# A change to a kernel

A Trainium2 kernel in raw Bass. Each change is traced through the code before it is run; then its result is given, and at the end why.

## The inputs

From the reference program:

~~~python
D_MODEL = 1024
BATCH = 1
SEQ = 256
DEPTH = 2
N_MIXERS = 3
GDN_DK = 128
GDN_DV = 128
GDN_HEADS = D_MODEL // GDN_DK
GDN_CONV = 4
GDN_CHUNK = 64
GDN_QK = GDN_HEADS * GDN_DK
GDN_V = GDN_HEADS * GDN_DV
GDN_IN = 2 * GDN_QK + 2 * GDN_V + 2 * GDN_HEADS
MOBA_DH = 128
MOBA_HEADS = D_MODEL // MOBA_DH
MOBA_BLOCK = 256
MOBA_TOPK = 3
MOBA_QBLOCK = 16
ROPE_THETA = 500000.0
ROPE_DIMS = MOBA_DH // 4
RET_DK = 256
RET_DV = 512
RET_HEADS = D_MODEL // RET_DK
RET_CHUNK = 128
XPOS_BASE = 10000.0
D_FF = ((8 * D_MODEL + 3 * 256 - 1) // (3 * 256)) * 256
DEEPNORM_ALPHA = (2 * DEPTH) ** 0.25
DEEPNORM_BETA = (8 * DEPTH) ** -0.25
LN_EPS = 1e-5
NORM_EPS = 1e-6
NEG_INF = -1e30
F32 = jnp.float32
DEPTH_2 = 1
GRID_W = 64
CTX_LEN = 256
FF_HALF = 2816
F_GROUPS = 4
F_GROUP_DIM = 128
F_WIDTH = F_GROUPS * F_GROUP_DIM
M_HEADS = 4
M_HEAD_DIM = 256
M_WIDTH = M_HEADS * M_HEAD_DIM
CONV_K = 3
CHUNK = 128
N_ADA = 9
EPS = 1e-6
COL_F = 0
COL_Q = COL_F + F_WIDTH
def setup_inputs(seed=0):
    out = dict(first_inputs(seed))
    for name, value in second_inputs(seed + 1).items():
        if name != "x":
            out[name + "_2"] = value
    return out
def setup_inputs(seed=0):
    import zlib
    import numpy as np
    out = dict(_drawn_inputs(seed))
    spreads = {}
    factors = {'a_norm_g': 21.558, 'conv_b_2': 40.029, 'head_g_2': 4.151}
    for name, (base, spread) in spreads.items():
        noise = np.random.default_rng([zlib.crc32(name.encode()), seed]).standard_normal(out[name].shape)
        drawn = base * np.exp(spread * noise) if base else spread * noise
        out[name] = jnp.asarray(drawn.astype(out[name].dtype))
    for name, factor in factors.items():
        out[name] = (out[name] * factor).astype(out[name].dtype)
    return out
~~~

## The kernel

This version passes the check below. Parts that the changes do not touch are left out, as marked.

~~~python
from contextlib import ExitStack
import numpy as np
import concourse.bass as bass
from concourse import mybir
F32 = mybir.dt.float32
F32R = mybir.dt.float32r
ALU = mybir.AluOpType
ACT = mybir.ActivationFunctionType
AX = mybir.AxisListType.X
P = 128
T = 256
TT = T // P
D = 1024
KD = D // P
# ... lines 15 to 19 left out
CC = 256
# ... lines 21 to 23 left out
M_HEADS = 4
MD = 256
# ... lines 26 to 28 left out
TAKES_OVER = {
    "gate_diag": ("diag_a", 4), "gate_row": ("diag_b", 4),
# ... lines 31 to 39 stand in the diff
    "cell": ("g_hi", 4), "kw": ("g_lo", 4), "ones_col": ("o_ps", 4), "cell_ps": ("osq", 4),
    "w_diff": ("osum", 4), "s_t": ("omean", 4), "cm_ps": ("orn", 4), "hden": ("clev", 24),
    "nq": ("norms", 2), "hneg": ("squares", 8),
# ... lines 43 to 48 left out
COL_F, COL_Q, COL_K, COL_V, COL_O, COL_GATES = 0, 512, 1536, 2560, 3584, 4608
COL_BR = COL_GATES + 4 * M_HEADS
# ... lines 51 to 57 left out
def shape_tables():
# ... lines 59 to 71 left out
    rope = np.stack([np.cos(ang), np.sin(ang)], 1).reshape(TT, P, 2, half)
# ... lines 73 to 79 stand in the diff
    table = np.zeros((P, N_TABLE), np.float32)
    for name, (at, width) in TABLES.items():
# ... lines 82 to 88 left out
    def __init__(self, name, n, kind, src, k=KD, evicted=None, own=None):
        self.name, self.n, self.kind, self.src, self.k = name, n, kind, src, k
        self.evicted, self.own = evicted, own
        self.cut, self.bank, self.last_in, self.before = [0] * n, [0] * n, [None] * n, 0
def walk(q, body, only=None):
# ... lines 94 to 98 left out
def build(nc, A, out):
# ... lines 100 to 106 left out
    ah = sb("ah", [P, KD, T], F32R)
    al = sb("al", [P, KD, T], F32R)
    x0 = sb("x0", [P, TT, D])
# ... lines 110 to 121 left out
    def at(name, kb, shape, dt=F32):
        size = int(np.prod(shape[1:])) * 4
        assert kb * 1024 + size <= ARENA * 1024, name
        return nc.alloc_sbuf_tensor_at(name, shape, dt, offset=base + int(kb * 1024))
    g_raw = at("g_raw", 51, [P, KD, 16])
    def tab(name, *dims):
        off, width = TABLES[name]
        ap = table[:, off:off + width]
        return ap.rearrange("p (a b) -> p a b", a=dims[0]) if dims else ap
    xn = at("xn", 66, [P, TT, D])
    tadd = at("tadd", 74, [P, 2, 512])
    ps = [ctx.enter_context(nc.psum_tensor(f"ps{n}", [P, 512], F32)) for n in range(8)]
    def bank(n, a):
        return ps[n][:, :].rearrange("p (a b) -> p a b", a=a)
    taken_cols = [0]
    def sm(width):
        a = small[:, taken_cols[0]:taken_cols[0] + width]
        taken_cols[0] += width
        assert taken_cols[0] <= N_SMALL
        return a
    sems = {}
    def S(name, value=None):
        old, ended = TAKES_OVER.get(name, (name, 0))
        if old not in sems:
            sems[old] = ctx.enter_context(nc.semaphore(old))
        return sems[old] if value is None else (sems[old], value + ended)
# ... lines 148 to 192 left out
    segs = {}
# ... lines 194 to 222 left out
        segs[q.name] = q
# ... lines 224 to 250 left out
    def evicted(name, j):
        q = segs[name]
        return S(q.evicted, q.before + j + 1)
# ... lines 254 to 265 left out
    def used(name, j):
        return S("used", segs[name].cut[j] + 1)
# ... lines 268 to 303 left out
    def products(pe, out_ap, pairs):
        last = None
        n = len(pairs)
        for i, (a, b) in enumerate(pairs):
            last = pe.matmul(out_ap, a, b, start=(i == 0), stop=(i == n - 1))
        return last
    def stream_pe(pe, name, xh, xl, more=lambda j: None, turn=None, only=None, ready=lambda j, tt: None):
        q = segs[name]
        def body(j, c, b):
# ... lines 313 to 357 left out
            if turn and j == 0:
# ... lines 359 to 366 left out
                last.then_inc(S("used"), 1)
                more(j)
                return
            for f in range(2):
                pairs = []
# ... lines 372 to 379 left out
                last = products(pe, ps[b][:, f * CC:f * CC + CC], pairs)
            last.then_inc(S("used"), 1)
            more(j)
        walk(q, body, only)
    ident, ones = tab("ident"), tab("ones")
# ... lines 385 to 391 stand in the diff
        [("a_conv", A["a_conv"][0].rearrange("j (r c) -> (j r) c", c=P), 96),
# ... lines 393 to 409 left out
        for name, _, n in members:
# ... lines 411 to 413 left out
    def col(name, i=0, n=1):
        g, r, _ = where[name]
        return cols[:, g, bass.ds(i + r, n)]
    def load_first(act):
        act.dma_start(table[:, 0:P], A["table"][:, 0:P]).then_inc(S("ident_in"), 16)
        for tt in range(TT):
            act.dma_start(x0[:, tt, :], A["x"][0, tt * P:tt * P + P, :]).then_inc(S(f"x_in{tt}"), 16)
    def load_params(act):
        for g, members in enumerate(groups):
            for name, src, n in members:
                r = where[name][1]
# ... lines 425 to 434 stand in the diff
        pe.wait_ge(*S("tables_in", 16))
        pe.wait_ge(*S("params_in", 16 * N_PARAM_DMA))
        for g in range(4):
            n = GROUP_ROWS[g]
            last = pe.transpose(ps[3][:, g * P:g * P + n], prow[0:n, g, :], ident[0:n, 0:n])
# ... lines 440 to 463 left out
        tt, kh = b // 2, b % 2
        return buf[:, 4 * kh:4 * kh + 4, tt * P:tt * P + P]
    def turn_act(act, n, last_of=None):
        for b in range(4):
            if n:
                act.wait_ge(*S("shifted", 4 * (n - 1) + b + 1))
                src = turn_buf(n, b)
            else:
                act.wait_ge(*S("turned", b + 1))
                src = bank(4 + b, 4)
# ... lines 474 to 477 left out
    def turn_buf(n, b):
        buf = turn4[:, b, :] if n in (1, 2, 3, 8) else xn[:, b // 2, 512 * (b % 2):512 * (b % 2) + 512] if n == 7 \
            else tadd[:, b % 2, :]
        return buf.rearrange("p (a b) -> p a b", a=4)
    def turn_dve(dve, n, scale=None):
        deep = 4 if n in (1, 2, 3, 7, 8) else 2
        def lo(b):
# ... lines 485 to 544 left out
        for tt in range(TT):
# ... lines 546 to 552 left out
        for tt in range(TT):
# ... lines 554 to 561 left out
        for tt in range(TT):
# ... lines 563 to 646 left out
    deca = at("deca", 32, [P, 2, HG, P])
# ... lines 648 to 652 left out
    erow = at("erow", 76, [P, HG, P])
# ... lines 654 to 657 left out
    wlev = x1f[:, 0:1024].rearrange("p (g a b) -> p g a b", g=2, a=HG)
    clev = x1f[:, 1024:2048].rearrange("p (g a b) -> p g a b", g=2, a=HG)
    gbf = gb[:, :, :].rearrange("p t d -> p (t d)")
    decl = gbf[:, 1024:2048].rearrange("p (n a b) -> p n a b", n=2, a=HG)
# ... lines 662 to 671 left out
    def heads(g):
        return slice(HG * g, HG * g + HG)
    def over(mask):
        return mask.unsqueeze(1).to_broadcast([P, HG, P])
    def per_head(c):
        return c.unsqueeze(2).to_broadcast([P, HG, P])
# ... lines 678 to 707 stand in the diff
                for tt in range(TT):
                    pe.matmul(ps[7][:, 128 + 16 * tt:136 + 16 * tt], tab("uf"), g_g[:, tt, :],
                              start=True, stop=True)
                    last = pe.matmul(ps[7][:, 136 + 16 * tt:144 + 16 * tt], ones, g_g[:, tt, :],
# ... lines 712 to 723 left out
    def gdn_gates_act(act):
        act.wait_ge(*S("params_in", 16 * N_PARAM_DMA))
        act.activation(g_ea, a_log, ACT.Exp).then_inc(S("exp_a"), 1)
        act.wait_ge(*S("ba", 2))
        act.activation(bexp, ba[:, :, 0:8], ACT.Exp, scale=-1.0).then_inc(S("exp_b"), 1)
        act.activation(g_exp, g_exp, ACT.Exp, scale=-1.0).then_inc(S("exp_s"), 1)
        act.wait_ge(*S("exp_b", 1))
        act.activation(lnb, bexp, ACT.Ln, bias=1.0).then_inc(S("ln_b"), 1)
        act.wait_ge(*S("exp_s", 1))
        act.activation(g_ln, g_exp, ACT.Ln, bias=1.0).then_inc(S("ln_s"), 1)
# ... lines 734 to 736 left out
        dve.tensor_scalar(negr[:, :], tab("uf"), -1.0, float(2 ** 100), ALU.add, ALU.mult)\
# ... lines 738 to 828 left out
        cum, total = g_cum[:, :, 0:8], g_cum[:, :, 8:16]
# ... lines 830 to 850 left out
        tt, g = n // 2, n % 2
# ... lines 852 to 892 left out
        tt, g = n // 2, n % 2
# ... lines 894 to 898 left out
        for sem, full, used_, buf, row in (("decl", "row_b", "low", decl, row_b),
                                           ("deca", "row_am", "att", deca, row_a)):
# ... lines 901 to 906 left out
        tt, g = n // 2, n % 2
# ... lines 908 to 928 left out
        tt, g = n // 2, n % 2
# ... lines 930 to 1105 left out
        tt, g = n // 2, n % 2
# ... lines 1107 to 1110 left out
        tt, g = n // 2, n % 2
# ... lines 1112 to 1184 left out
        for tt in range(TT):
# ... lines 1186 to 1217 left out
        for tt in range(TT):
# ... lines 1219 to 1250 left out
        for tt in range(TT):
# ... lines 1252 to 1292 left out
        for tt in range(TT):
# ... lines 1294 to 1444 left out
    MODS = [(1, 1, 0, 0), (1, 4, 3, 2), (0, 1, 0, 0), (0, 4, 3, 2), (0, 7, 6, 4)]
# ... lines 1446 to 1498 left out
        dst = ada[:, 8 * part:8 * part + 8, :].rearrange("p (i f) w -> p f i w", f=2)
        bias = col("b_ada", 8 * part, 8).rearrange("p (i f) -> p f i", f=2)
        src = ada_bank(part)[:, 256:512].rearrange("p (f i w) -> p f i w", f=2, i=4)[:, :, :, 0:2]
# ... lines 1502 to 1505 left out
        for i, (w, scale, _, g) in enumerate(MODS):
# ... lines 1507 to 1521 left out
        w, _, shift, _ = MODS[i]
# ... lines 1523 to 1525 left out
        buf = g_diag[:, :] if n < 2 else xn[:, 0, :]
# ... lines 1527 to 1570 left out
        for tt in range(TT):
# ... lines 1572 to 1581 left out
                pool.tensor_tensor(x[:, tt, :], x[:, tt, :], xn[:, tt, :], ALU.add).then_inc(S("res"), 1)
    def res_dve(dve, n, x=None):
        dve.wait_ge(*S("gate_row", 2 * n + 2))
        for tt in range(TT):
# ... lines 1586 to 1598 left out
                dve.tensor_tensor(x[:, tt, :], x[:, tt, :], xn[:, tt, :], ALU.add).then_inc(S("res"), 1)
    def rms_act(act, n, x, sem, count, step=1):
        if n == 0:
            act.wait_ge(*S("ln_done", 6))
            act.wait_ge(*S("turned", 16))
        for tt in range(TT):
            act.wait_ge(*S(sem, count + step * tt))
            act.activation(xn[:, tt, :], x[:, tt, :], ACT.Square, accum_out=rms_ss[:, tt:tt + 1])\
               .then_inc(S("rms_sq"), 1)
    def rms_pool(pool, n):
        for tt in range(TT):
            c = rms_ss[:, tt:tt + 1]
            pool.wait_ge(*S("rms_sq", 2 * n + tt + 1))
            pool.tensor_scalar(c, c, 1.0 / D, EPS, ALU.mult, ALU.add).then_inc(S("rms_mean"), 1)
            pool.wait_ge(*S("rms_mean", 2 * n + tt + 1))
            pool.tensor_tensor(c, c, half_neg[:, 0:1], ALU.pow).then_inc(S("rms_rn"), 1)
    def rms_dve(dve, n, x):
        for tt in range(TT):
            dve.wait_ge(*S("rms_rn", 2 * n + tt + 1))
            dve.tensor_scalar(xn[:, tt, :], x[:, tt, :], rms_ss[:, tt:tt + 1], None, ALU.mult)\
               .then_inc(S("rows_ready"), 1)
    def ffn_banks(tt, h):
        return ps[4 + 2 * tt + h][:, :]
    NH, W1 = M_HEADS, MD + 1
    kt = at("kt", 0, [P, KD, T])
    k_tok = at("k_tok", 8, [P, TT, D])
    v_aug = at("v_aug", 16, [P, TT, NH, W1])
    qt = at("qt", 25.125, [P, KD, T])
    hsum = at("hsum", 33.125, [P, TT, NH, MD])
    tap_x = at("tap_x", 41.125, [P, RING, 2 * T])
# ... lines 1629 to 1643 stand in the diff
    TAP_COL = {"c_k": 8, "l_k": 8, "l_q": 0}
    def conv_act(act, name, dst, more=lambda j: None):
        q, n = segs[name], CONVS[name]
        def silu(j):
            act.wait_ge(*S("taps3", 6 * (4 * n + j) + 6))
            slot = j % RING
            act.activation(dst[:, 2 * j:2 * j + 2, :].rearrange("p a t -> p (a t)"),
                           tap_y[:, slot, :], ACT.Silu).then_inc(S("conv3"), 1)
        for j in range(q.n):
            c = q.cut[j]
            slot, b = j % RING, q.bank[j]
            act.wait_ge(*S("used", c + 1))
            wait_from(act, *S("taps3", 6 * (4 * n + j - RING) + 6))
            for f in range(2):
                act.activation(tap_x[:, slot, T * f:T * f + T], ps[b][:, T * f:T * f + T],
                               ACT.Identity, bias=col("b_in", IN_COL[name] + 2 * j + f))\
                   .then_inc(S("tap_in" if f == 0 else "taken_a"), 1)
            if j:
                silu(j - 1)
            cut_ahead(act, c)
            more(j)
        silu(q.n - 1)
    def conv_dve(dve, name, more=lambda j: None):
        q, n = segs[name], CONVS[name]
        for j in range(q.n):
            c = q.cut[j]
            slot, i0 = j % RING, 6 * (4 * n + j)
            dve.wait_ge(*evicted(name, j))
            dve.wait_ge(*S("tap_in", 4 * n + j + 1))
            wait_from(dve, *S("conv3", 4 * n + j - RING + 1))
            k = TAP_COL[name] + 2 * j
            x = [tap_x[:, slot, T * f:T * f + T] for f in range(2)]
            y = [tap_y[:, slot, T * f:T * f + T] for f in range(2)]
            for f in range(2):
                dve.tensor_scalar(y[f], x[f], col("conv_w", 16 + k + f), col("conv_b", k + f),
                                  ALU.mult, ALU.add).then_inc(S("taps3"), 1)
            for f in range(2):
                dve.wait_ge(*S("taps3", i0 + f + 1))
                dve.scalar_tensor_tensor(y[f][:, 1:T], x[f][:, 0:T - 1], col("conv_w", k + f),
                                         y[f][:, 1:T], ALU.mult, ALU.add).then_inc(S("taps3"), 1)
            for f in range(2):
                dve.wait_ge(*S("taps3", i0 + f + 3))
                dve.scalar_tensor_tensor(y[f][:, 0:T - 1], x[f][:, 1:T], col("conv_w", 32 + k + f),
                                         y[f][:, 0:T - 1], ALU.mult, ALU.add).then_inc(S("taps3"), 1)
            cut_ahead(dve, c)
            more(j)
    def values_dve(dve, name, more=lambda j: None):
        q = segs[name]
        dve.wait_ge(*S("vrow_in", 16))
        for j in range(q.n):
            c = q.cut[j]
            if j % 2:
                dve.wait_ge(*S("used", c + 1))
                if name == "l_v":
                    dve.wait_ge(*S("cell_ps", 4 * j + 4))
                row = gb[:, 1, 512 * (j // 2):512 * (j // 2) + 512].rearrange("p (a b) -> p a b", a=2)
                for tt in range(TT):
                    dve.tensor_tensor(v_aug[:, tt, j - 1:j + 1, 0:MD], bank(q.bank[j - 1 + tt], 2), row,
                                      ALU.add).then_inc(S("taken_d"), 1)
# ... lines 1703 to 1821 stand in the diff
            if b == 0:
# ... lines 1823 to 1834 left out
    def update_pe(pe, u):
        h = u // 2
# ... lines 1837 to 1844 stand in the diff
            i = 2 * u + tt
            pe.wait_ge(*S("kw", i + 1))
            for kk in range(2):
                last = pe.matmul(ps[4 + 2 * (u % 2) + kk][:, 0:W1], kw[i % 2][:, kk * P:kk * P + P],
                                 v_aug[:, tt, h, :], start=(tt == 0), stop=(tt == 1))
            last.then_inc(S("cell_ps"), 1)
    def update_act(act, u):
        h, d = u // 2, u % 2
# ... lines 1853 to 1863 stand in the diff
        for kk in range(2):
            dve.tensor_copy(cell[:, d, h, kk, :], ps[4 + 2 * (u % 2) + kk][:, 0:W1]).then_inc(S("cell"), 1)
    def piece(t, i):
        return ((0, t, 6), (1, t, 7), (1 - t, 1 - t, 2))[i]
    def mask_dve(dve):
        dve.wait_ge(*S("row_am", 4))
        dve.wait_ge(*S("row_b", 4))
        dve.tensor_scalar(identr[:, :], ident, -1.0, None, ALU.mult).then_inc(S("m_mask"), 1)
    def cm_pe(pe, t):
        tile = slice(t * P, t * P + P)
        pe.wait_ge(*S("m_scan", 4))
        pe.wait_ge(*S("m_mask", 1))
        if t == 0:
            pe.wait_ge(*S("cell", 16))
            pe.wait_ge(*evicted("l_q", 3))
        for i in range(3):
            d, _, b = piece(t, i)
            wait_from(pe, *S("w_exp", 12 * (t - 1) + 4 * i + 4))
            if t and i < 2:
                pe.wait_ge(*S(("nq", "num")[i], 4))
            if i < 2:
# ... lines 1885 to 1897 stand in the diff
        for b, k in ((4, t), (5, 1 - t)):
            for h in range(NH):
                for kk in range(2):
                    last = pe.matmul(bank(b, NH)[:, h, :], kt[:, 2 * h + kk, k * P:k * P + P],
# ... lines 1902 to 1914 stand in the diff
            dve.wait_ge(*S("w_exp", 12 * t + 4 * i + 4))
            dve.scalar_tensor_tensor(s_t(t, i), bank(5 if i == 2 else 4, NH), MD ** -0.5, s_t(t, i),
                                     ALU.mult, ALU.mult).then_inc(S("s_t"), 1)
    def part_banks(h):
        return ((0, 1), (6, 7))[h % 2]
    def part_pe(pe, t, d):
# ... lines 1921 to 1927 stand in the diff
            q_bank, v_bank = part_banks(h)
            wait_from(pe, *S("nq", i - 1))
            if h == 1:
                pe.wait_ge(*S("w_exp", (8, 20, 20, 20)[2 * t + d]))
# ... lines 1932 to 1942 left out
    def part_act(act, t, d):
        for h in range(NH):
# ... lines 1945 to 1951 stand in the diff
        for h in range(NH):
            dve.wait_ge(*S("sv_ps", 4 * s + h + 1))
            dve.wait_ge(*S("nq", 4 * s + h + 1))
# ... lines 1955 to 1961 stand in the diff
        dve.reciprocal(den, den).then_inc(S("hrec"), 1)
# ... lines 1963 to 1984 left out
    def lat_in_act(act, name, j):
        dst = xft if name == "l_f" else sig_o
        c, b = segs[name].cut[j], segs[name].bank[j]
        act.wait_ge(*S("used", c + 1))
        for f in range(2):
            act.activation(dst[:, 2 * j + f, :], ps[b][:, T * f:T * f + T], ACT.Identity,
                           bias=col("b_in", (0 if name == "l_f" else 28) + 2 * j + f))\
               .then_inc(S("sig_first" if f == 0 else "taken_a"), 1)
    def gates_act(act):
# ... lines 1994 to 1996 left out
        for j in range(q.n):
            c = q.cut[j]
            act.wait_ge(*S("used", c + 1))
            for f in range(2):
                act.activation(sig_b[:, 2 * j + f, :], ps[q.bank[j]][:, T * f:T * f + T], ACT.Sigmoid,
                               bias=col("b_br", 2 * j + f))\
# ... lines 2003 to 2135 left out
    def skip_cuts(eng, name, only=None):
# ... lines 2137 to 2139 left out
    def _(sp):
        load_stream(sp)
    @block.tensor
    def _(pe):
# ... lines 2144 to 2166 left out
        ffn_pe(pe, 2, gate=0, down_turn=5)
# ... lines 2168 to 2179 stand in the diff
            if j == 3:
                k_tok_pe(pe, (2, 3))
        stream_pe(pe, "c_v", ah, al, context_rows)
# ... lines 2183 to 2185 left out
        def updates(todo):
# ... lines 2187 to 2200 stand in the diff
        part_pe(pe, 0, 0)
        stream_pe(pe, "l_o", ah, al, only=[0])
# ... lines 2203 to 2210 left out
        pe.wait_ge(*S("w_exp", 24))
# ... lines 2212 to 2218 left out
    def _(act):
# ... lines 2220 to 2249 left out
        def second_rows(e, j):
# ... lines 2251 to 2255 left out
            small_weight_load(e, 1, w_in, COL_GATES)
        ffn_act(act, 2, gate=0, up_work=second_rows, down_work=lambda e: turn_act(e, 5, "up2"))
        res_act(act, segs["down2"])
# ... lines 2259 to 2266 stand in the diff
                cut_ahead(act, c)
            if j == 1:
                m_rows_act(act, 0)
# ... lines 2270 to 2279 left out
        def keys_and_gates(j):
# ... lines 2281 to 2286 stand in the diff
            cut_ahead(act, c)
# ... lines 2288 to 2294 stand in the diff
        lat_in_act(act, "l_f", 1)
# ... lines 2296 to 2319 left out
        for tt in range(TT):
            for h in range(2):
                act.wait_ge(*S("res_half", 2 * tt + h + 1))
                half = slice(512 * h, 512 * h + 512)
                act.dma_start(out[tt * P:tt * P + P, half], x0[:, tt, half]).then_inc(S("out_done"), 16)
# ... lines 2325 to 2333 stand in the diff
        ln_rows(dve, 0)
# ... lines 2335 to 2359 left out
        def second_rows_dve(e, j):
# ... lines 2361 to 2377 stand in the diff
        turn_dve(dve, 7, mod_scale(3))
        update_dve(dve, 0)
        update_dve(dve, 1)
# ... lines 2381 to 2394 stand in the diff
        cut_ahead(dve, segs["l_o"].cut[0])
# ... lines 2396 to 2412 left out
    def _(pool):
# ... lines 2414 to 2434 left out
        res_pool(pool, 0, x1)
# ... lines 2436 to 2441 stand in the diff
        turn_pool(pool, 7, mod_shift(3))
# ... lines 2443 to 2457 left out
    A = {name: nc.dram_tensor("in_" + name, v.shape, F32, kind="ExternalInput").ap()
         for name, v in arrays.items()}
# ... lines 2460 to 2463 left out
~~~

## The check

Each version is built for the chip and then run in the instruction-level simulator with its race detector on. The run must end, and the outputs must be finite and agree with the reference within bounds. A version can fail by a data race, a semaphore race, a deadlock, NaN or inf, wrong values, a read of memory that it has not written, or a refusal by the build. The simulator fills memory that was never written with NaN and refuses most reads of bytes that still belong to an earlier tile.

## Change 1, to the kernel above

~~~diff
--- before.py
+++ after.py
@@ -31,9 +31,9 @@
     "gate_ps": ("qk_ps", 4), "res_scaled": ("vbeta", 4), "res_sq": ("kdg", 4),
     "res_a": ("kv_ps", 4), "res_rn": ("low", 4), "res": ("row_a", 2), "rms_sq": ("row_b", 4),
     "rms_mean": ("att", 4), "rms_rn": ("inv0", 4), "taps3": ("inv0_ps", 4), "conv3": ("invcopy", 4),
-    "m_gate": ("clev0", 4), "m_soft": ("w_ps", 24), "m_log": ("wlev", 24),
-    "m_exp": ("twt_ps", 24), "m_rows_ps": ("invup", 20), "m_rows": ("invtup", 24),
-    "m_first": ("row_am", 4), "m_next": ("decl", 16), "m_scan": ("deca", 16), "m_nlast": ("erow", 2),
+    "m_f": ("clev0", 4), "m_soft": ("w_ps", 24), "m_log": ("wlev", 24),
+    "m_exp": ("twt_ps", 24), "m_r": ("invup", 20), "m_cum": ("invtup", 24),
+    "m_gw": ("row_am", 4), "m_next": ("decl", 16), "m_scan": ("deca", 16), "m_nlast": ("erow", 2),
     "m_ddiff": ("qdec", 2), "m_mt": ("u_ps", 2), "m_dec": ("u", 2), "m_dd": ("s_ps", 2),
     "m_cols_ps": ("st", 2), "m_cols": ("wt_ps", 2), "m_cols0": ("wt", 2), "m_wk": ("v_ps", 2),
     "m_a": ("vnew", 2), "m_em": ("onorm", 4), "k_tok": ("ot_ps", 4), "k_tok_ps": ("gated", 4),
@@ -73,7 +73,7 @@
     t["rope"] = rope.transpose(1, 0, 2, 3).reshape(P, 64)
     sel = np.zeros((P, 4, P))
     for h in range(4):
-        sel[h, h] = 1
+        sel[h, h] = sel[32 + h, h] = 1
     t["sel"] = sel.reshape(P, 4 * P)
     th = 2 * np.pi * (i[:, None] * i[None, :] % P) / P
     t["cd"], t["nsd"] = np.cos(th) / np.sqrt(P), -np.sin(th) / np.sqrt(P)
@@ -385,7 +385,7 @@
     eps_col = sm(1)
     half_neg = sm(32)
     a_log, dt_bias = sm(8), sm(8)
-    gate_bias = sm(16)
+    gate_bias = sm(1)
     two = lambda v, n: v.rearrange("(r c) -> r c", c=P)[0:n]
     b_in = A["b_in_2"][0]
     groups = [
@@ -425,10 +425,18 @@
                 act.dma_start(prow[r:r + n, g, :], src).then_inc(S("params_in"), 16)
         act.dma_start(a_log, A["a_a_log"].broadcast_to([P, 8])).then_inc(S("params_in"), 16)
         act.dma_start(dt_bias, A["a_dt_bias"].broadcast_to([P, 8])).then_inc(S("params_in"), 16)
-        act.dma_start(gate_bias, A["b_in_2"][:, COL_GATES:COL_BR].broadcast_to([P, 16]))\
-           .then_inc(S("params_in"), 16)
+        act.wait_ge(*S("bias_zero", 2))
+        for d in range(2):
+            for c in range(2):
+                row, at_ = 64 * c + 32 * d, COL_GATES + 8 * d + 4 * c
+                act.dma_start(gate_bias[row:row + 4, :],
+                              A["b_in_2"][0, at_:at_ + 4].rearrange("(h o) -> h o", o=1))\
+                   .then_inc(S("params_in"), 16)
         act.dma_start(table[:, P:N_TABLE], A["table"][:, P:N_TABLE]).then_inc(S("tables_in"), 16)
-    N_PARAM_DMA = sum(len(m) for m in groups) + 3
+    N_PARAM_DMA = sum(len(m) for m in groups) + 6
+    def setup_dve(dve):
+        dve.memset(gate_bias[0:64, :], 0.0).then_inc(S("bias_zero"), 1)
+        dve.memset(gate_bias[64:128, :], 64.0).then_inc(S("bias_zero"), 1)
     def setup_pool(pool):
         pool.memset(half_neg, -0.5).then_inc(S("powers"), 1)
     def params_pe(pe):
@@ -678,30 +686,28 @@
     def small_weight_load(act, n, w, off):
         act.dma_start(g_raw[:, :, :], w.rearrange("(k p) n -> p k n", p=P)[:, :, off:off + 16])\
            .then_inc(S("gates_in"), 16)
-    def small_weight_cut(dve, n):
-        dve.wait_ge(*S("gates_in", 16 * (n + 1)))
+    def small_weight_cut(dve):
+        dve.wait_ge(*S("gates_in", 16))
         dve.tensor_copy(swh[:, :, :], g_raw[:, :, :]).then_inc(S("gates_cut"), 1)
-        dve.wait_ge(*S("gates_cut", 2 * n + 1))
+        dve.wait_ge(*S("gates_cut", 1))
         dve.tensor_tensor(swl[:, :, :], g_raw[:, :, :], swh[:, :, :].bitcast(F32), ALU.subtract)\
            .then_inc(S("gates_cut"), 1)
-    def gates_pe(pe, n, out_bank):
-        pe.wait_ge(*S("gates_cut", min(2 * n + 2, 4)))
-        if n == 1:
-            pe.wait_ge(*S("gate_row", 4))
+    def gates_pe(pe):
+        pe.wait_ge(*S("gates_cut", 2))
         for tt in range(TT):
             pairs = []
             c = slice(tt * P, tt * P + P)
             for k in range(KD):
                 pairs += [(ah[:, k, c], swh[:, k, :]), (ah[:, k, c], swl[:, k, :]),
                           (al[:, k, c], swh[:, k, :])]
-            last = products(pe, ps[out_bank][:, 16 * tt:16 * tt + 16], pairs)
+            last = products(pe, ps[7][:, 16 * tt:16 * tt + 16], pairs)
         last.then_inc(S("gates_ps"), 1)
     def gdn_in_pe(pe):
         pe.wait_ge(*S("act_lo", 4))
         def more(j):
             if j == 0:
                 params_pe(pe)
-                gates_pe(pe, 0, 7)
+                gates_pe(pe)
             if j == 2:
                 pe.wait_ge(*S("g", 1))
                 pe.wait_ge(*S("ba", 1))
@@ -1629,15 +1635,15 @@
     tap_y = at("tap_y", 33.125, [P, RING, 2 * T])
     kw = [at(f"kw{i}", (24.0625, 63.25)[i], [P, MD]) for i in range(2)]
     cell = at("cell", 47.125, [P, 2, NH, 2, W1])
-    m_r0, m_cm0, m_a, m_r1, m_s1, m_cm1 = (at(f"m_row{kb}_{i}", kb, [P, 2, T])
-                                           for i, kb in enumerate((74, 76, 39.125, 72, 74, 76)))
+    gwh, gwl = at("gwh", 25.125, [P, KD, P], F32R), at("gwl", 29.125, [P, KD, P], F32R)
+    m_sp, m_s, m_r, m_cm = ([at(f"m_row{n}{kb}", kb, [P, T]) for n, kb in enumerate(kbs)]
+                            for kbs in ((74, 72), (75, 73), (76, 74), (77, 76)))
+    m_a = at("m_a", 77, [P, T])
     w_buf = [at(f"w_buf{kb}", kb, [P, 512]) for kb in (8, 10, 12, 14, 72, 74)]
     m_nq = at("m_nq", 63.25, [P, NH, W1])
-    m_gate = sm(32).rearrange("p (t d c h) -> p t d c h", t=2, d=2, c=2)
-    m_sp, m_mx = (sm(16).rearrange("p (t d h) -> p t d h", t=2, d=2) for _ in range(2))
-    m_state, m_zero, m_nlast = sm(2), sm(2), sm(2)
-    m_wkc = sm(16).rearrange("p (d t h) -> p d t h", d=2, t=2)
-    m_col = sm(48).rearrange("p (d t c h) -> p d t c h", d=2, t=2, c=3)
+    m_state, m_zero, m_nlast = sm(1), sm(1), sm(1)
+    m_wkc = sm(16).rearrange("p (t d h) -> p t d h", t=2, d=2)
+    m_col = sm(48).rearrange("p (c t d h) -> p c t d h", c=3, t=2, d=2)
     m_den = sm(8).rearrange("p (s h) -> p s h", s=2)
     CONVS = {"c_k": 0, "l_k": 1, "l_q": 2}
     IN_COL = {"c_k": 12, "l_k": 12, "l_q": 4}
@@ -1703,119 +1709,115 @@
             if name == "l_v" or j < 3:
                 cut_ahead(dve, c)
             more(j)
-    def m_gates_dve(dve, n):
-        dve.wait_ge(*S("gates_ps", n + 2))
-        flat_g = m_gate.rearrange("p t d c h -> p t (d c h)")
-        dve.tensor_tensor(flat_g, ps[3][:, 0:32].rearrange("p (t c) -> p t c", t=2),
-                          gate_bias.unsqueeze(1).to_broadcast([P, 2, 16]), ALU.add)\
-           .then_inc(S("m_gate"), 1)
-        dve.wait_ge(*S("m_gate", n + 1))
-        f = m_gate[:, :, :, 1, :]
-        dve.tensor_scalar(m_mx, f, -1.0, 0.0, ALU.mult, ALU.max).then_inc(S("m_soft"), 1)
-        dve.tensor_scalar(m_sp, f, -1.0, None, ALU.mult).then_inc(S("m_soft"), 1)
-        dve.wait_ge(*S("m_soft", 4 * n + 2))
-        dve.tensor_tensor(m_sp, m_sp, f, ALU.max).then_inc(S("m_soft"), 1)
+    ROWS = slice(0, 36)
+    DIRS = (slice(0, 32), slice(32, 36))
+    def gate_weights_pool(pool):
+        pool.wait_ge(*used("down3", segs["down3"].n - 1))
+        pool.memset(gwh[:, :, :].bitcast(F32), 0.0).then_inc(S("gw_zero"), 1)
+        pool.memset(gwl[:, :, :].bitcast(F32), 0.0).then_inc(S("gw_zero"), 1)
+    def gate_weights_dve(dve):
+        dve.wait_ge(*S("gates_in", 32))
+        dve.wait_ge(*S("gw_zero", 2))
+        w = g_raw[:, :, :].rearrange("p k (d c h) -> p k d c h", d=2, c=2)
+        hi, lo = (g[:, :, :].rearrange("p k (c d r) -> p k d c r", c=2, d=2) for g in (gwh, gwl))
+        for c in range(2):
+            dve.tensor_copy(hi[:, :, :, c, 0:4], w[:, :, :, c, :]).then_inc(S("m_gw"), 1)
+        for c in range(2):
+            dve.wait_ge(*S("m_gw", c + 1))
+            dve.tensor_tensor(lo[:, :, :, c, 0:4], w[:, :, :, c, :], hi[:, :, :, c, 0:4].bitcast(F32), ALU.subtract)\
+               .then_inc(S("m_gw"), 1)
+    def m_gates_pe(pe, n):
+        pe.wait_ge(*S("m_gw", 4))
+        if n == 0:
+            pe.wait_ge(*S("gate_row", 4))
+        else:
+            pe.wait_ge(*S("m_r", 1))
+        pairs = []
+        for k in range(KD):
+            pairs += [(gwh[:, k, 0:100], ah[:, k, :]), (gwh[:, k, 0:100], al[:, k, :]), (gwl[:, k, 0:100], ah[:, k, :])]
+        products(pe, ps[3][0:100, 0:T], pairs).then_inc(S("gates_ps"), 1)
+    def m_gates_act(act, n):
+        act.wait_ge(*S("gates_ps", n + 2))
+        act.activation(m_sp[n][ROWS, :], ps[3][64:100, 0:T], ACT.Identity, bias=gate_bias[64:100, :])\
+           .then_inc(S("m_f"), 1)
+    def m_size_dve(dve, n):
+        f, least = m_sp[n][ROWS, :], m_s[n][ROWS, :]
+        dve.wait_ge(*S("m_f", n + 1))
+        dve.tensor_scalar(least, f, 0.0, None, ALU.min).then_inc(S("m_soft"), 1)
+        dve.wait_ge(*S("m_soft", 3 * n + 1))
+        dve.scalar_tensor_tensor(f, least, -2.0, f, ALU.mult, ALU.add).then_inc(S("m_soft"), 1)
+    def m_soft_act(act, n):
+        f = m_sp[n][ROWS, :]
+        act.wait_ge(*S("m_soft", 3 * n + 2))
+        act.activation(f, f, ACT.Exp, scale=-1.0).then_inc(S("m_exp"), 1)
+        act.wait_ge(*S("m_exp", n + 1))
+        act.activation(f, f, ACT.Ln, bias=1.0).then_inc(S("m_log"), 1)
+    def along(buf, d):
+        a = buf[DIRS[d], :]
+        return a[:, ::-1] if d else a
+    def m_rows_dve(dve, n):
+        sp, cum, r, cm = m_sp[n], m_s[n], m_r[n], m_cm[n]
+        if n == 0:
+            for buf in (m_zero, m_nlast, m_state):
+                dve.memset(buf[ROWS, :], 0.0).then_inc(S("m_zeros"), 1)
         dve.wait_ge(*S("m_log", n + 1))
-        dve.tensor_tensor(m_sp, m_sp, m_mx, ALU.add).then_inc(S("m_soft"), 1)
-    def m_gates_act(act, n):
-        act.wait_ge(*S("m_soft", 4 * n + 3))
-        act.activation(m_sp, m_sp, ACT.Exp, scale=-1.0).then_inc(S("m_exp"), 1)
-        act.wait_ge(*S("m_exp", n + 1))
-        act.activation(m_sp, m_sp, ACT.Ln, bias=1.0).then_inc(S("m_log"), 1)
-    def front(d):
-        return d
-    def row(buf, d):
-        return buf[0:4, d, :]
-    def m_rows_pe(pe, n):
-        pe.wait_ge(*S("m_soft", 4 * n + 4))
-        if n == 0:
-            pe.wait_ge(*S("res_scaled", 8))
-        else:
-            pe.wait_ge(*S("cell", 16))
+        dve.tensor_tensor(sp[ROWS, :], sp[ROWS, :], cum[ROWS, :], ALU.subtract).then_inc(S("m_soft"), 1)
+        dve.wait_ge(*S("m_soft", 3 * n + 3))
+        dve.wait_ge(*S("m_zeros", 3))
         for d in range(2):
-            u = tab("uf" if d == 0 else "ub")
-            for tt in range(TT):
-                o = ps[4][0:4, T * d + P * tt:T * d + P * tt + P]
-                pe.matmul(o, m_gate[:, tt, d, 0, :], ident, start=(d == tt == 0), stop=False)
-                if tt != front(d):
-                    pe.matmul(o, m_sp[:, front(d), d, :], ones, start=False, stop=False)
-                pe.matmul(o, m_sp[:, tt, d, :], u, start=False, stop=(d == tt == 1))
+            dve.tensor_tensor_scan(along(cum, d), along(sp, d), along(sp, d), m_zero[DIRS[d], :], ALU.add, ALU.max)\
+               .then_inc(S("m_cum"), 1)
+        dve.wait_ge(*S("m_cum", 2 * n + 2))
+        dve.scalar_tensor_tensor(r[ROWS, :], ps[3][ROWS, 0:T], gate_bias[ROWS, :], cum[ROWS, :], ALU.add, ALU.add)\
+           .then_inc(S("m_r"), 1)
+        dve.wait_ge(*S("m_r", n + 1))
+        if n:
+            dve.wait_ge(*S("m_next", 2))
         for d in range(2):
-            u = tab("uf" if d == 0 else "ub")
-            for tt in range(TT):
-                if n == 0:
-                    last = pe.matmul(ps[5][0:4, d:d + 1], m_sp[:, tt, d, :], ones[:, 0:1],
-                                     start=(tt == 0), stop=(tt == 1))
-                else:
-                    o = ps[5][0:4, T * d + P * tt:T * d + P * tt + P]
-                    if tt != front(d):
-                        pe.matmul(o, m_sp[:, front(d), d, :], ones, start=(d == tt == 0), stop=False)
-                    last = pe.matmul(o, m_sp[:, tt, d, :], u, start=(d == tt == 0), stop=(d == tt == 1))
-        last.then_inc(S("m_rows_ps"), 1)
-    def m_rows_dve(dve, n):
-        r, cm, init = ((m_r0, m_cm0, m_zero), (m_r1, m_cm1, m_state))[n]
-        dve.wait_ge(*S("m_rows_ps", n + 1))
-        dve.tensor_copy(r[0:4, :, :].rearrange("p d t -> p (d t)"), ps[4][0:4, :]).then_inc(S("m_rows"), 1)
-        if n == 0:
-            dve.memset(m_zero[0:4, :], 0.0).then_inc(S("m_first"), 1)
-            dve.wait_ge(*S("m_first", 1))
-        else:
-            dve.tensor_copy(m_s1[0:4, :, :].rearrange("p d t -> p (d t)"), ps[5][0:4, :])\
-               .then_inc(S("m_rows"), 1)
-            dve.wait_ge(*S("m_next", 2))
-        dve.wait_ge(*S("m_rows", 1 if n == 0 else 3))
-        for d in range(2):
-            a, b = row(r, d), row(cm, d)
-            if d:
-                a, b = a[:, ::-1], b[:, ::-1]
-            dve.tensor_tensor_scan(b, a, a, init[0:4, d:d + 1], ALU.max, ALU.max).then_inc(S("m_scan"), 1)
+            init = (m_zero, m_state)[n]
+            dve.tensor_tensor_scan(along(cm, d), along(r, d), along(r, d), init[DIRS[d], :], ALU.max, ALU.max)\
+               .then_inc(S("m_scan"), 1)
         dve.wait_ge(*S("m_scan", 2 * n + 2))
         if n == 0:
             for d in range(2):
-                last = cm[0:4, d, (T - 1, 0)[d]:(T, 1)[d]]
-                dve.tensor_scalar(m_nlast[0:4, d:d + 1], last, -1.0, None, ALU.mult).then_inc(S("m_nlast"), 1)
-                dve.tensor_tensor(m_state[0:4, d:d + 1], last, ps[5][0:4, d:d + 1], ALU.subtract)\
-                   .then_inc(S("m_next"), 1)
+                p, t = slice(32 * d, 32 * d + 4), slice((T - 1, 0)[d], (T, 1)[d])
+                dve.tensor_scalar(m_nlast[p, :], cm[p, t], -1.0, None, ALU.mult).then_inc(S("m_nlast"), 1)
+                dve.tensor_tensor(m_state[p, :], cm[p, t], cum[p, t], ALU.subtract).then_inc(S("m_next"), 1)
         else:
-            dve.tensor_tensor(m_s1[0:4, :, :], m_cm1[0:4, :, :], m_s1[0:4, :, :], ALU.subtract)\
-               .then_inc(S("m_mt"), 1)
+            dve.tensor_tensor(cum[ROWS, :], cm[ROWS, :], cum[ROWS, :], ALU.subtract).then_inc(S("m_mt"), 1)
     def m_rows_act(act, n):
         if n == 0:
             act.wait_ge(*S("m_nlast", 2))
-            for d in range(2):
-                act.activation(row(m_r0, d), row(m_r0, d), ACT.Exp, bias=m_nlast[0:4, d:d + 1])\
-                   .then_inc(S("m_wk"), 1)
+            act.activation(m_r[0][ROWS, :], m_r[0][ROWS, :], ACT.Exp, bias=m_nlast[ROWS, :]).then_inc(S("m_wk"), 1)
             return
         act.wait_ge(*S("m_scan", 4))
-        for d in range(2):
-            act.activation(row(m_a, d), row(m_cm1, d), ACT.Exp, scale=-1.0, bias=m_state[0:4, d:d + 1])\
-               .then_inc(S("m_a"), 1)
+        act.activation(m_a[ROWS, :], m_cm[1][ROWS, :], ACT.Exp, scale=-1.0, bias=m_state[ROWS, :])\
+           .then_inc(S("m_a"), 1)
         act.wait_ge(*S("m_mt", 1))
-        act.activation(m_s1[0:4, :, :], m_s1[0:4, :, :], ACT.Exp, scale=-1.0).then_inc(S("m_em"), 1)
+        act.activation(m_s[1][ROWS, :], m_s[1][ROWS, :], ACT.Exp, scale=-1.0).then_inc(S("m_em"), 1)
     def m_cols_pe(pe, n):
         if n == 0:
-            pe.wait_ge(*S("m_wk", 2))
-            out_, kinds = ps[4], [m_r0]
+            pe.wait_ge(*S("m_wk", 1))
+            pe.wait_ge(*S("res_scaled", 8))
+            kinds = [m_r[0]]
         else:
-            pe.wait_ge(*S("m_a", 2))
+            pe.wait_ge(*S("m_a", 1))
             pe.wait_ge(*S("m_em", 1))
-            pe.wait_ge(*evicted("l_q", 3))
-            out_, kinds = ps[1], [m_r1, m_a, m_s1]
-        for d in range(2):
+            pe.wait_ge(*S("cell", 16))
+            kinds = [m_r[1], m_a, m_s[1]]
+        for c, buf in enumerate(kinds):
             for tt in range(TT):
-                for c, buf in enumerate(kinds):
-                    at_ = ((d * 2 + tt) * len(kinds) + c) * 4
-                    last = pe.matmul(out_[:, at_:at_ + 4], buf[0:4, d, tt * P:tt * P + P], ident[0:4, 0:4],
-                                     start=True, stop=True)
+                at_ = 36 * (TT * c + tt)
+                last = pe.matmul(ps[4][:, at_:at_ + 36], buf[ROWS, tt * P:tt * P + P], ident[ROWS, 0:36],
+                                 start=True, stop=True)
         last.then_inc(S("m_cols_ps"), 1)
     def m_cols_dve(dve, n):
         dve.wait_ge(*S("m_cols_ps", n + 1))
-        if n == 0:
-            dve.tensor_copy(m_wkc, ps[4][:, 0:16].rearrange("p (d t h) -> p d t h", d=2, t=2))\
-               .then_inc(S("m_cols"), 1)
-        else:
-            dve.tensor_copy(m_col, ps[1][:, 0:48].rearrange("p (d t c h) -> p d t c h", d=2, t=2, c=3))\
-               .then_inc(S("m_cols"), 1)
+        for c in range((1, 3)[n]):
+            dst = m_wkc if n == 0 else m_col[:, c, :, :, :]
+            for d in range(2):
+                src = ps[4][:, 72 * c:72 * c + 72].rearrange("p (t r) -> p t r", t=TT)[:, :, 32 * d:32 * d + 4]
+                dve.tensor_copy(dst[:, :, d, :], src).then_inc(S("m_cols"), 1)
     def k_tok_pe(pe, blocks):
         for b in blocks:
             tt, kh = b // 2, b % 2
@@ -1837,8 +1839,7 @@
         if u == 0:
             pe.wait_ge(*evicted("c_v", 3))
             pe.wait_ge(*S("ones_col", 1))
-            pe.wait_ge(*S("m_cols", 1))
-            pe.wait_ge(*S("m_next", 2))
+            pe.wait_ge(*S("m_cols", 2))
             pe.wait_ge(*S("k_tok", 4))
         wait_from(pe, *S("cell", 2 * (u - 1)))
         for tt in range(TT):
@@ -1853,11 +1854,11 @@
         for tt in range(TT):
             i = 2 * u + tt
             if i == 0:
-                act.wait_ge(*S("m_cols", 1))
+                act.wait_ge(*S("m_cols", 2))
                 act.wait_ge(*S("k_tok", 4))
             wait_from(act, *S("cell_ps", i - 1))
             act.activation(kw[i % 2][:, :], k_tok[:, tt, h * MD:h * MD + MD], ACT.Copy,
-                           scale=m_wkc[:, d, tt, h:h + 1]).then_inc(S("kw"), 1)
+                           scale=m_wkc[:, tt, d, h:h + 1]).then_inc(S("kw"), 1)
     def update_dve(dve, u):
         h, d = u // 2, u % 2
         dve.wait_ge(*S("cell_ps", 2 * u + 2))
@@ -1885,13 +1886,13 @@
                 left, right = ((identr, negr), (negr, identr))[d]
                 pe.matmul(bank(b, NH), left[:, :], over(right[:, :]), start=True, stop=False)
             for h in range(NH):
-                last = pe.matmul(bank(b, NH)[:, h, :], tab("sel", 4)[0:4, h, :], m_cm1[0:4, d, tile],
+                last = pe.matmul(bank(b, NH)[:, h, :], tab("sel", 4)[32 * d:32 * d + 4, h, :], m_cm[1][32 * d:32 * d + 4, tile],
                                  start=(i == 2 and h == 0), stop=(h == NH - 1))
             last.then_inc(S("cm_ps"), 1)
     def st_pe(pe, t):
         if t == 0:
             pe.wait_ge(*S("conv3", 12))
-            pe.wait_ge(*S("m_rows", 3))
+            pe.wait_ge(*S("m_cols", 8))
             pe.wait_ge(*S("cell", 16))
         else:
             pe.wait_ge(*S("s_t", 3))
@@ -1902,13 +1903,13 @@
                                      qt[:, 2 * h + kk, t * P:t * P + P], start=(kk == 0), stop=(kk == 1))
         last.then_inc(S("st_ps"), 1)
     def weights_act(act, t):
-        act.wait_ge(*S("m_cols", 2))
+        act.wait_ge(*S("m_cols", 8))
         for i in range(3):
             d, k, b = piece(t, i)
             act.wait_ge(*S("cm_ps", 3 * t + i + 1))
             for h in range(NH):
                 act.activation(s_t(t, i)[:, h, :], bank(b, NH)[:, h, :], ACT.Exp, scale=-1.0,
-                               bias=m_col[:, d, k, 0, h:h + 1]).then_inc(S("w_exp"), 1)
+                               bias=m_col[:, 0, k, d, h:h + 1]).then_inc(S("w_exp"), 1)
     def weights_dve(dve, t):
         dve.wait_ge(*S("st_ps", t + 1))
         for i in range(3):
@@ -1921,7 +1922,7 @@
         tile = slice(t * P, t * P + P)
         other = d == 1 - t
         pe.wait_ge(*S("cell", 16))
-        pe.wait_ge(*S("m_cols", 2))
+        pe.wait_ge(*S("m_cols", 8))
         pe.wait_ge(*evicted("l_v", 3))
         for h in range(NH):
             i = 4 * (2 * t + d) + h
@@ -1945,7 +1946,7 @@
             i = 4 * (2 * t + d) + h
             act.wait_ge(*S("qc_ps", i + 1))
             wait_from(act, *S("hout", i - 3))
-            act.activation(m_nq[:, h, :], ps[part_banks(h)[0]][:, 0:W1], ACT.Copy, scale=m_col[:, d, t, 1, h:h + 1])\
+            act.activation(m_nq[:, h, :], ps[part_banks(h)[0]][:, 0:W1], ACT.Copy, scale=m_col[:, 1, t, d, h:h + 1])\
                .then_inc(S("nq"), 1)
     def part_dve(dve, t, d):
         s = 2 * t + d
@@ -1955,7 +1956,7 @@
             dve.tensor_tensor(m_nq[:, h, :], m_nq[:, h, :], ps[part_banks(h)[1]][:, 0:W1], ALU.add).then_inc(S("num"), 1)
         den, n = m_den[:, s % 2, :], m_nq[:, :, MD]
         dve.wait_ge(*S("num", 4 * s + 4))
-        dve.scalar_tensor_tensor(den, n, -1.0, m_col[:, d, t, 2, :], ALU.mult, ALU.max).then_inc(S("hneg"), 1)
+        dve.scalar_tensor_tensor(den, n, -1.0, m_col[:, 2, t, d, :], ALU.mult, ALU.max).then_inc(S("hneg"), 1)
         dve.wait_ge(*S("hneg", s + 1))
         dve.tensor_tensor(den, den, n, ALU.max).then_inc(S("hden"), 1)
         dve.wait_ge(*S("hden", s + 1))
@@ -2168,12 +2169,8 @@
         pe.wait_ge(*S("act_lo", 24))
         ffn_pe(pe, 3, gate=1, down_turn=6)
         pe.wait_ge(*S("act_lo", 28))
-        gates_pe(pe, 1, 3)
-        stream_pe(pe, "c_k", ah, al)
-        pe.wait_ge(*S("m_gate", 1))
+        stream_pe(pe, "c_k", ah, al, lambda j: m_gates_pe(pe, 0) if j == 1 else None)
         def context_rows(j):
-            if j == 0:
-                m_rows_pe(pe, 0)
             if j == 2:
                 m_cols_pe(pe, 0)
                 k_tok_pe(pe, (0, 1))
@@ -2187,14 +2184,13 @@
             return lambda j: update_pe(pe, todo[j]) if j in todo else None
         def keys_and_gates(j):
             if j == 1:
-                gates_pe(pe, 2, 3)
+                m_gates_pe(pe, 1)
             updates({0: 2, 1: 3, 3: 4})(j)
         stream_pe(pe, "l_k", ah, al, keys_and_gates, turn=7)
-        pe.wait_ge(*S("m_gate", 2))
         stream_pe(pe, "l_v", ah, al, updates({0: 5, 1: 6, 2: 7}))
-        stream_pe(pe, "l_q", ah, al, lambda j: m_rows_pe(pe, 1) if j == 0 else None)
+        stream_pe(pe, "l_q", ah, al, lambda j: m_cols_pe(pe, 1) if j == 1 else None)
+        pe.wait_ge(*S("m_r", 2))
         stream_pe(pe, "l_f", ah, al, only=[0])
-        m_cols_pe(pe, 1)
         st_pe(pe, 0)
         cm_pe(pe, 0)
         stream_pe(pe, "l_f", ah, al, only=[1])
@@ -2259,8 +2255,13 @@
         ffn_act(act, 3, gate=1, up_work=lambda e, j: rms_act(e, 2, x1, "res", 1) if j == UP_AT else None,
                 down_work=lambda e: turn_act(e, 6, "up3"))
         res_act(act, segs["down3"])
-        m_gates_act(act, 0)
-        conv_act(act, "c_k", kt, lambda j: rms_act(act, 3, x0, "res", 3) if j == 2 else None)
+        def context_gates(j):
+            if j == 1:
+                m_gates_act(act, 0)
+            if j == 2:
+                m_soft_act(act, 0)
+                rms_act(act, 3, x0, "res", 3)
+        conv_act(act, "c_k", kt, context_gates)
         q = segs["c_v"]
         def context_rows(j, c, b):
             if j < 3:
@@ -2281,6 +2282,8 @@
             if j == 1:
                 m_gates_act(act, 1)
             else:
+                if j == 2:
+                    m_soft_act(act, 1)
                 update_act(act, {0: 3, 2: 4, 3: 5}[j])
         conv_act(act, "l_k", kt, keys_and_gates)
         def value_cuts(j, c, b):
@@ -2288,7 +2291,7 @@
             if j < 2:
                 update_act(act, 6 + j)
         walk(segs["l_v"], value_cuts)
-        conv_act(act, "l_q", qt, lambda j: m_rows_act(act, 1) if j == 2 else None)
+        conv_act(act, "l_q", qt, lambda j: m_rows_act(act, 1) if j == 0 else None)
         lat_in_act(act, "l_f", 0)
         cut_ahead(act, segs["l_f"].cut[0])
         weights_act(act, 0)
@@ -2325,9 +2328,10 @@
         act.wait_ge(*S("out_done", 64))
     @block.vector
     def _(dve):
+        setup_dve(dve)
         turn_dve(dve, 0)
         start_cuts(dve)
-        small_weight_cut(dve, 0)
+        small_weight_cut(dve)
         gdn_in_dve(dve)
         gdn_dve(dve)
         ln_sums_of_out(dve, 0, segs["g_out"])
@@ -2361,17 +2365,21 @@
             if j != UP_AT:
                 return
             rms_dve(e, 1, x0)
-            small_weight_cut(e, 1)
         ffn_dve(dve, 2, up_work=second_rows_dve, down_work=lambda e: turn_dve(e, 5, mod_scale(2)))
         res_dve(dve, 0)
         ffn_dve(dve, 3, up_work=lambda e, j: rms_dve(e, 2, x1) if j == UP_AT else None, down_work=lambda e: turn_dve(e, 6, mod_scale(1)))
-        m_gates_dve(dve, 0)
+        gate_weights_dve(dve)
         mask_dve(dve)
         res_dve(dve, 1)
-        conv_dve(dve, "c_k", lambda j: rms_dve(dve, 3, x0) if j == 2 else None)
+        def context_gates_dve(j):
+            if j == 1:
+                m_size_dve(dve, 0)
+            if j == 2:
+                rms_dve(dve, 3, x0)
+            if j == 3:
+                m_rows_dve(dve, 0)
+        conv_dve(dve, "c_k", context_gates_dve)
         def context_rows_dve(j):
-            if j == 0:
-                m_rows_dve(dve, 0)
             if j == 2:
                 m_cols_dve(dve, 0)
         values_dve(dve, "c_v", context_rows_dve)
@@ -2381,14 +2389,15 @@
         cut_ahead(dve, segs["c_v"].cut[3])
         def cells_and_gates(j):
             if j == 1:
-                m_gates_dve(dve, 1)
+                m_size_dve(dve, 1)
             if j:
                 update_dve(dve, j + 1)
+            if j == 3:
+                m_rows_dve(dve, 1)
         conv_dve(dve, "l_k", cells_and_gates)
         values_dve(dve, "l_v", lambda j: update_dve(dve, 5 + j) if j < 3 else None)
-        conv_dve(dve, "l_q", lambda j: m_rows_dve(dve, 1) if j == 1 else None)
+        conv_dve(dve, "l_q", lambda j: m_cols_dve(dve, 1) if j == 2 else None)
         cut_ahead(dve, segs["l_f"].cut[0])
-        m_cols_dve(dve, 1)
         weights_dve(dve, 0)
         part_dve(dve, 0, 0)
         cut_ahead(dve, segs["l_f"].cut[1])
@@ -2436,6 +2445,7 @@
         gate_rows_pool(pool, 1)
         rms_pool(pool, 2)
         turn_pool(pool, 6, mod_shift(1))
+        gate_weights_pool(pool)
         res_pool(pool, 1, x0)
         rms_pool(pool, 3)
         ones_pool(pool)
~~~

### Trace

1. Hunks in order.
- TAKES_OVER: `m_f`, `m_r`, `m_cum` and `m_gw` replace four names on clev0, invup, invtup and row_am.
- Table: `sel` also gets rows 32..35.
- `gate_bias` becomes one column, with four 4-row DMAs and two memsets (`bias_zero`).
- `small_weight_cut` loses its second use, `gates_pe` its second and third.
- New `gwh`/`gwl` at 25.125/29.125 KB; row buffers of 1 KB at 72..78 KB; `m_wkc`/`m_col` reordered.
- The gate chain now runs in row layout: ps[3][0:100, 0:256], scans for the cumulative sum, `m_cols_pe` into ps[4] both times.
- Consumers use `m_cols` 2 and 8, with new indices.
- The PE, ACT, DVE and Pool schedules move the calls.

2. Bias. `setup_dve` is first on DVE and gives `bias_zero` 2; SP waits for 2 before the DMAs. Their rows are 0, 32, 64 and 96, with sources COL_GATES + 8d + 4c. DMA count: two broadcasts plus four is 6, equal to `+ 6`. ACT has waited for all `params_in` in `gdn_gates_act`; the later `m_f` carries that to DVE. Rows 68..95 hold 64.0, rows 4..31 hold 0.

3. Gate weights. The view "(c d r)" puts column 64c+32d+h in `gwh`; `w` reads raw column 8d+4c+h. The bias rows agree. Columns 4..31 of each group are zero from the memsets, so lhsT 0:100 is fully written. `m_gw`: two copies give 1, 2; waits c+1; subtractions give 3, 4; PE waits 4. Each operand has three free dimensions at most, with both SBUF inputs starting in quadrant 0. The memsets go through `.bitcast(F32)` into an F32R tensor; zero is exact in either form, but a builder rule about F32R producers is not settled by any printed line.

4. Memory of gwh/gwl. Each is 8·128·4 = 4096 bytes: 25.125 to 29.125 to 33.125. `kw0` ends at 25.0625, `hsum`/`tap_y` start at 33.125, so among the buffers declared with them only `qt` overlaps. `qt` is written by the silu of l_q; ACT has already waited `gates_ps` 3 in `m_gates_act(act, 1)`, posted by the last matmul that reads gwh/gwl. The memsets wait for the last down3 use. Most other arena users at that place are left out. `g_raw` (51 to 51.5) lies under `cell` (47.125 to 63.19), but the first cell write is later on DVE, behind the waits that prove the subtractions ran up to c=1's inputs; the second subtraction's completion reaches DVE through PE's `m_gw` 4, then `gates_ps`, `m_f`. What FFN 3 does at 51 KB is left out.

5. Does ps[3] get overwritten while held? `m_gates_pe(0)` waits `gate_row` 4. Results are read by ACT (64:100) and DVE (0:36) before `m_r` 1; `m_gates_pe(1)` waits `m_r` 1. The removed `m_gate` waits stood before c_v and l_v. Bank assignment of the streams is left out. The later phase uses banks 0, 1, 2, 4, 5, 6, 7 for cm, st and parts, which leaves bank 3 for l_f/l_o, and `m_r` 2 is waited before l_f. Whether c_v or l_v ever takes bank 3 cannot be shown; the old gates for n=1 took ps[3] in mid l_k with no eviction wait, which suggests they do not.

6. Arithmetic. least = min(f,0); f − 2·least = |f|; Ln(1+Exp(−|f|)) − least = softplus(−f). `m_soft` counts for n=0: waits 1, 2, 3; n=1: 4, 5, 6. Scan with add then max: max(sp+state, sp) with sp ≥ 0 and state ≥ 0 is the running sum. r = i + bias + cum, as before. For d=1 both views are reversed, and the end column is 0; `m_state` = cm − cum there equals the old total form. Padded rows: f = 64, sp = 0 to rounding, cum 0, r 0, cm 0, Exp gives 1. All finite, so the K=36 product with `ident[ROWS, 0:36]` brings no NaN.

7. Partition legality. Slices start at 0, 32 or 64: 0:36, 32:36 (4 rows), 64:100 (36 rows). ACT reads ps[3][64:100] with bias 64:100 and writes 0:36. Could a row-tile clash arise in `cm_pe`? The Trainium skill's PSUM page says different row tiles must not write one bank at once. Each K=4 group in a bank has a single d, hence one row tile; within one call d=0 and d=1 go to separate banks (6, 7, 2), and bank 2, whose d changes with t, is written again only behind the `w_exp` wait. The full-array product before it in banks 6 and 7 was there already, but now meets a tile at row 32 for d=1. It is a 128-row product, not another tile of the same tiling mode; the page's measured collision covers tiles of one mode, and MATMULs complete in order by the TensorE page. No established fault.

8. Row buffers. n=0: 74, 75, 76, 77; n=1: 72, 73, 74, 76; `m_a` 77. `m_sp[0]` lies on `tadd`, used by turn 6; PE waits `act_lo` 28 before the gates. `m_sp[1]` lies in xn's end; its write waits `gates_ps` 3, after l_k block 0 with turn 7. `m_r[1]` over `m_sp[0]`: same engine, after `m_cum` 2. `m_cm[1]` over `m_r[0]`: its reader `m_cols_pe(0)` precedes `m_cols` 2, cell updates, then `m_rows_dve(1)`. `w_buf` 72/74 over `m_s[1]`/`m_r[1]`: `weights_act` waits `m_cols` 8, after PE read them; `m_cm[1]` at 76 stays clear.

9. Columns. at_ = 36·(2c+tt), last 180..215. DVE reads 72c, r = 32d..32d+3. Two copies for n=0, six for n=1: 2 then 8. `st_pe` waits 8 before bank 4. `m_cols_pe(1)` waits `cell` 16, so banks 4..7 have been read. At n=0 the next `k_tok_pe` runs at once; its bank and its `b == 0` wait are left out. If it waited `m_cols` 1 on bank 4, the second copy would race. The old `update_pe` was where `m_next` 2 guarded ps[5], which points to k_tok staying off banks 4 and 5; a doubt only.

10. Cycles? c_k: PE block 1 then gates; ACT j=1 posts `m_f`; DVE j=1 posts `m_soft` 2; ACT j=2 posts `m_log`, then squares; DVE j=2 rms, j=3 rows. `gate_weights_dve` waits Pool, which waits PE's last down3; the down3 cuts come from `ffn_dve` before. l_k: `m_r` 1 is past; ACT j=1, DVE j=1, ACT j=2, DVE j=3 close similarly, `update_dve(4)` at j=3 is fed by kw of ACT j=2. l_q: ACT j=0 needs `m_scan` 4 from l_k; PE j=1 needs `cell` 16 from l_v j=2; DVE j=2 copies. No cycle.

11. Semaphores. m_r, m_cum, m_gw take over finished counts. `mask_dve` waits row_am 4 after m_gw has passed 6, so it cannot block. Three new names (`bias_zero`, `gw_zero`, `m_zeros`) add semaphores; the total cannot be formed from the printed lines.

12. Weighing. No printed line yields a certain fault. The residual doubts are hidden: k_tok's bank, stream use of bank 3, the semaphore total, FFN 3 near 51 KB. The riskiest new access is the long hold of ps[3], closed by `pe.wait_ge(*S("m_r", 1))` and the `m_r` 2 wait before l_f. The forecast is a pass.

Verdict before the run: it passes the check (chance of passing: 72 in 100).

### Result

The version failed with a data race.

~~~text
PsumBankConflict: PSUM bank conflict (core 0): DVE READ(ps3) and the earlier PE WRITE(ps3) both use PSUM bank 3, partitions 0-31, and nothing orders them: the earlier instruction is PE instruction #7872 and engine DVE is only synchronized with PE instructions through #7800.
Prior Instruction I-9667 :  PE Matmult out=[dt.float32@ps3_set:[[512, 128], [1, 512]]] in=[dt.float32r@whi_set+1536:[[6144, 128], [1, 512]], dt.float32r@al_set+896:[[2048, 128], [1, 128]]] start_tensor_calc=False stop_tensor_calc=False tile_size=(128, 128) tile_position=(0, 0)  update:S[used]++1
Current Instruction I-16882 : DVE TensorScalarPtr wait:S[invtup]>=26 out=[dt.float32@m_row076_98_set:[[256, 36], [1, 256]]] in=[dt.float32@ps3_set:[[512, 36], [1, 256]], dt.float32@small_set+49:[[740, 36], [1, 1]], dt.float32@m_row075_96_set:[[256, 36], [1, 256]]] op0=AluOpType.add reverse0=False op1=AluOpType.add reverse1=False apply_transpose=False is_tensor_scalar_addr=False is_scalar_tensor_tensor=True is_tensor_tensor_scan=False negate_second_output=False  update:S[invup]++1
~~~

## Trying a fix

The message's current instruction is the `m_r` addition in `m_rows_dve(dve, 0)`: output `m_row076_98`, own wait `invtup` 26, which is `m_cum` 2 plus 24. The earlier instruction, I-9667, writes all 512 columns of ps3 from `al` at 896, that is k = 3, second token tile; it is likely an even block of `c_v`. The headline puts it at PE #7872, while DVE knows PE only through #7800. The change removed the `m_gate` 1 wait before `c_v`, yet DVE now reads ps[3] in its `c_k` j == 3 step. A wait for `m_r` 1 before `c_v` must replace it, since that read is the last. `l_v` has the same slip: its `m_gate` 2 wait went, and `m_r` 2 is awaited only before `l_f`. Moving that wait up also covers `l_q` and `l_f`.

~~~diff
--- before.py
+++ after.py
@@ -2177,4 +2177,5 @@
             if j == 3:
                 k_tok_pe(pe, (2, 3))
+        pe.wait_ge(*S("m_r", 1))
         stream_pe(pe, "c_v", ah, al, context_rows)
         turn_pe(pe, 7, xn)
@@ -2188,7 +2189,7 @@
             updates({0: 2, 1: 3, 3: 4})(j)
         stream_pe(pe, "l_k", ah, al, keys_and_gates, turn=7)
+        pe.wait_ge(*S("m_r", 2))
         stream_pe(pe, "l_v", ah, al, updates({0: 5, 1: 6, 2: 7}))
         stream_pe(pe, "l_q", ah, al, lambda j: m_cols_pe(pe, 1) if j == 1 else None)
-        pe.wait_ge(*S("m_r", 2))
         stream_pe(pe, "l_f", ah, al, only=[0])
         st_pe(pe, 0)
~~~

Both value streams now start after the ACT and DVE reads of ps[3]. The new risk is a cycle. `m_r` 1 needs only `c_k` work. `m_r` 2 follows `update_dve(dve, 4)`, whose products PE issues in `l_k` block 3, before the wait. No count or space total changes. A second fault may still be hidden, in the k_tok banks, the overlaid row buffers or the partition-32 tiles of `cm_pe`, so a pass is likely but not sure. Chance of passing: 77 in 100.

The patched version passed the check.

The run bears out the cause for `c_v`. The `l_v` slip, stated as fact, rests on left-out bank lines, and no run tested its hunk alone. The patch cures the fault without a chip run, but gives up overlap of each value stream with the row work. "`m_r` 1 needs only `c_k` work" is false: `rms_dve(dve, 3, x0)` precedes it and waits for Pool's `rms_rn`. "must" is too strong: a wait before the first block on bank 3 would do.

## Why change 1 failed

The deciding rule is in the message and in the Trainium skill's PSUM page: two engines on one bank and quadrant must be ordered. Before the change, the `m_gate` waits directly ahead of `c_v` and `l_v` covered DVE's read of `ps[3]`. On a chip (not run) the unordered accesses could collide, or DVE could read value products as gate rows.

The trace in hindsight. Step 5 went wrong. It noted "The removed `m_gate` waits stood before c_v and l_v", then leaned on "took ps[3] in mid l_k with no eviction wait, which suggests they do not". That old call speaks only for l_k, not for the value streams `c_v` and `l_v`. A `m_gate` wait placed directly before each value stream had one visible purpose: `m_gate` was the increment of the instruction that read `ps[3]`. The bank table is left out, but those two deleted lines pointed to the reuse, and the runs bear it out for c_v. The `m_r` 1 wait that step 5 names is real, but PE meets it only after all of c_v, so it does not protect the read from that stream.

Step 12 repeats the error, calling the hold "closed by" `m_r` 1 and the `m_r` 2 wait before l_f; the latter likewise comes after l_v. Step 9's doubt about the second `m_cols` copy and k_tok's bank concerns lines the patched version keeps, so it was no failing fault.

To carry over. When a change deletes a wait that stood before a stream and moves the last read of a PSUM bank later, find which read the deleted wait covered. Then check that the stream's first write to that bank is still ordered after the later read. Any wait that proves this will do, before the stream or inside it ahead of that write; a wait that comes only after the write does not.
